# A change to a kernel

A Trainium2 kernel in raw Bass. Each change is traced through the code before it is run; then its result is given, and at the end why.

## The inputs

From the reference program:

~~~python
D_MODEL = 1024
BATCH = 1
SEQ = 1024
DEPTH = 2
GRID_W = 64
CTX_LEN = 256
EPS = 1e-6
NEG_INF = -1e30
HEAD_DIM = 64
N_Q_HEADS = (D_MODEL // 2) // HEAD_DIM
N_KV_HEADS = N_Q_HEADS // 4
Q_GROUP = N_Q_HEADS // N_KV_HEADS
WINDOW = 128
BLOCK = 128
ROPE_BASE = 10000.0
ATT_WIDTH = N_Q_HEADS * HEAD_DIM
KV_WIDTH = N_KV_HEADS * HEAD_DIM
GM_WIDTH = D_MODEL // 2
GM_GROUPS = 8
GM_GROUP_DIM = GM_WIDTH // GM_GROUPS
CHUNK = 128
Q_END = ATT_WIDTH
KV_END = Q_END + 2 * KV_WIDTH
IN_WIDTH = KV_END + 2 * GM_WIDTH
MIX_WIDTH = ATT_WIDTH + GM_WIDTH
POOL_SIZES = (2, 4, 8, 16)
POOL_GROUPS = len(POOL_SIZES)
POOL_GROUP_DIM = D_MODEL // POOL_GROUPS
D_FF_DENSE = 256 * ((8 * D_MODEL // 3 + 255) // 256)
N_EXPERTS = 8
TOP_K = 2
D_FF_EXPERT = 7 * D_MODEL // 2
N_EVEN = (DEPTH + 1) // 2
N_ODD = DEPTH // 2
kernel_name = "hybrid_window_gmlp_pool_moe_dit"
_drawn_inputs = setup_inputs
def setup_inputs(seed: int = 0) -> dict:
    key = jax.random.key(seed)
    ks = jax.random.split(key, 24)
    D = D_MODEL
    f32 = jnp.float32
    nrm = lambda k, shp, s: jax.random.normal(k, shp, f32) * s
    return {
        "x": nrm(ks[0], (BATCH, SEQ, D), 1.0),
        "c": nrm(ks[1], (BATCH, D), 1.0),
        "ctx": nrm(ks[2], (BATCH, CTX_LEN, D), 1.0),
        "c_ctx": nrm(ks[3], (D,), 1.0),
        "w_ada": nrm(ks[4], (DEPTH, D, 6 * D), D ** -0.5),
        "b_ada": nrm(ks[5], (DEPTH, 6 * D), 0.02),
        "w_in": nrm(ks[6], (N_EVEN, D, IN_WIDTH), D ** -0.5),
        "attn_sink": nrm(ks[7], (N_EVEN, N_Q_HEADS), 1.0),
        "gm_gain": 1.0 + nrm(ks[8], (N_EVEN, GM_WIDTH), 0.1),
        "gm_w_s": nrm(ks[9], (N_EVEN, GM_GROUPS, CHUNK, CHUNK), CHUNK ** -0.5),
        "gm_b_s": 1.0 + nrm(ks[10], (N_EVEN, GM_GROUPS, CHUNK), 0.1),
        "w_out": nrm(ks[11], (N_EVEN, MIX_WIDTH, D), MIX_WIDTH ** -0.5),
        "ffn_w_gate": nrm(ks[12], (N_EVEN, D, D_FF_DENSE), D ** -0.5),
        "ffn_w_up": nrm(ks[13], (N_EVEN, D, D_FF_DENSE), D ** -0.5),
        "ffn_w_down": nrm(ks[14], (N_EVEN, D_FF_DENSE, D), D_FF_DENSE ** -0.5),
        "pool_w": nrm(ks[15], (N_ODD, POOL_GROUPS, POOL_GROUP_DIM, POOL_GROUP_DIM), POOL_GROUP_DIM ** -0.5),
        "pool_scale": 1.0 + nrm(ks[16], (N_ODD, D), 0.1),
        "router_w": nrm(ks[17], (N_ODD, D, N_EXPERTS), D ** -0.5),
        "moe_w_gate": nrm(ks[18], (N_ODD, N_EXPERTS, D, D_FF_EXPERT), D ** -0.5),
        "moe_w_up": nrm(ks[19], (N_ODD, N_EXPERTS, D, D_FF_EXPERT), D ** -0.5),
        "moe_w_down": nrm(ks[20], (N_ODD, N_EXPERTS, D_FF_EXPERT, D), D_FF_EXPERT ** -0.5),
        "final_gain": 1.0 + nrm(ks[21], (D,), 0.1),
    }
def setup_inputs(seed=0):
    import zlib
    import numpy as np
    out = dict(_drawn_inputs(seed))
    spreads = {}
    factors = {'attn_sink': 31.127}
    for name, (base, spread) in spreads.items():
        noise = np.random.default_rng([zlib.crc32(name.encode()), seed]).standard_normal(out[name].shape)
        drawn = base * np.exp(spread * noise) if base else spread * noise
        out[name] = __import__('jax').numpy.asarray(drawn.astype(out[name].dtype))
    for name, factor in factors.items():
        out[name] = (out[name] * factor).astype(out[name].dtype)
    return out
~~~

## The kernel

This version passes the check below. Parts that the changes do not touch are left out, as marked.

~~~python
import itertools
from contextlib import ExitStack
import numpy as np
import concourse.bass as bass
from concourse import mybir
P = 128
D = 1024
SEQ = 1024
CTX_LEN = 256
DEPTH = 2
GRID_W = 64
EPS = 1e-6
NEG_INF = -1e30
HEAD = 64
Q_HEADS = D // 2 // HEAD
# ... lines 16 to 30 left out
KD = D // P
# ... lines 32 to 34 left out
FB = CHUNK_FF // P
TOKENS = 512
TILES_PASS = TOKENS // P
EARLY_TILES = 3
ROUND = 16
W_OUT_ROWS = 2
W_OUT_BLOCKS = KD // W_OUT_ROWS
WIDTHS = tuple(range(P, TOKENS + 1, ROUND))
# ... lines 43 to 86 left out
def modulation_phase(nc, mod, dram, keep, first_load):
    F, R = mybir.dt.float32, mybir.dt.float32r
    ACT, ALU = mybir.ActivationFunctionType, mybir.AluOpType
    ctx = ExitStack()
    with ctx:
        def sb(n, s, d=F):
            return ctx.enter_context(nc.sbuf_tensor(f"mod_{n}", s, d))
        def ps(n, s):
            bank = ctx.enter_context(nc.psum_tensor(f"mod_{n}_ps", [P, 512], F))
# ... lines 96 to 121 left out
        turned, whole, rounded, split = sem("turned"), sem("whole"), sem("rounded"), sem("split")
# ... lines 123 to 257 left out
def projection_phase(nc, w_in, w_ada, dram, keep):
    F, R = mybir.dt.float32, mybir.dt.float32r
    ACT, ALU = mybir.ActivationFunctionType, mybir.AluOpType
    ctx = ExitStack()
    with ctx:
        def sb(n, s, d=F):
            return ctx.enter_context(nc.sbuf_tensor(f"proj_{n}", s, d))
        def ps(n, s):
            bank = ctx.enter_context(nc.psum_tensor(f"proj_{n}_ps", [P, 512], F))
# ... lines 267 to 270 left out
        W = 256
        w_hi = [sb(f"w_hi{i}", [P, KD, W], R) for i in range(2)]
# ... lines 273 to 275 left out
        w_lo, raw = zip((keep["w_first_lo"], keep["w_first_raw"]), in_place("w_lo1", [P, KD, W]))
# ... lines 277 to 291 left out
        rounded, split, mm, turned, turned_out, ready, chain, squared = (
            sem(n) for n in ("rounded", "split", "mm", "turned", "turned_out", "ready", "chain", "squared"))
        left = {"dve": sem("left_dve"), "act": sem("left_act")}
        PIECES = ["u0", "u1", "v0", "v1", "q0", "q1", "kv"]
        UNITS = [(i, t) for i, piece in enumerate(PIECES) for t in range(TX + TC if piece == "kv" else TX)]
        who = ["act" if PIECES[i][0] in "uv" else "dve" for i, _ in UNITS]
# ... lines 298 to 307 left out
        def _(sp):
            rows = w_in.rearrange("a (k p) f -> p (a k) f", p=P)
            for i, piece in enumerate(PIECES):
                if i >= 2:
                    sp.wait_ge(mm, last_unit[i - 2] + 1)
                to, done = raw[i % 2], raw_ld[i % 2]
# ... lines 314 to 323 left out
        def _(pe):
# ... lines 325 to 345 left out
            for u, (i, t) in enumerate(UNITS):
# ... lines 347 to 351 left out
                for k in range(KD):
                    wh, wl = w_hi[i % 2][:, k, :], w_lo[i % 2][:, k, :]
# ... lines 354 to 409 left out
        def _(dve):
# ... lines 411 to 450 left out
            for u, (i, t) in enumerate(UNITS):
# ... lines 452 to 479 left out
                parts = roped[n % 2].rearrange("p (h s d f) -> p h s d f", h=2, s=2, d=2)
# ... lines 481 to 500 left out
def attention_phase(nc, sink, w_ada, b_ada, gm, dram, keep):
    F, R = mybir.dt.float32, mybir.dt.float32r
    ACT, ALU, AX = mybir.ActivationFunctionType, mybir.AluOpType, mybir.AxisListType
    ctx = ExitStack()
    with ctx:
# ... lines 506 to 511 left out
        GROUP = Q_HEADS // (KV_WIDTH // HEAD)
# ... lines 513 to 578 left out
        def _(pe):
            def score(s):
                n, h = STEPS[s]
                first, last, at = band(n)
                side = h // GROUP
# ... lines 584 to 607 left out
            def value(g, quarter):
                n, h = STEPS[g * GROUP]
                first, last, _ = band(n)
                side = h // (Q_HEADS // 2)
# ... lines 612 to 765 left out
def mixer_output_phase(nc, gm, ffn_w, dram, keep):
    F, R = mybir.dt.float32, mybir.dt.float32r
    ACT, ALU = mybir.ActivationFunctionType, mybir.AluOpType
    ctx = ExitStack()
    with ctx:
        def sb(n, s, d=F):
            return ctx.enter_context(nc.sbuf_tensor(f"mix_{n}", s, d))
        def ps(n, s):
            bank = ctx.enter_context(nc.psum_tensor(f"mix_{n}_ps", [P, 512], F))
# ... lines 775 to 781 left out
        w_lo = sb("w_lo", [P, KD, D], R)
        w_hi = sb("w_hi", [P, KD, D], R)
        first = ctx.enter_context(nc.sbuf_tensor("mix_first", [VEC_ROWS, 2, P], F, side="right"))
# ... lines 785 to 1044 left out
def pool_phase(nc, pool_scale, router_w, ident, dram, keep):
    F, R = mybir.dt.float32, mybir.dt.float32r
    ACT, ALU = mybir.ActivationFunctionType, mybir.AluOpType
    ctx = ExitStack()
    with ctx:
        def sb(n, s, d=F):
            return ctx.enter_context(nc.sbuf_tensor(f"pool_{n}", s, d))
        def ps(n, s):
            bank = ctx.enter_context(nc.psum_tensor(f"pool_{n}_ps", [P, 512], F))
# ... lines 1054 to 1075 left out
        E = N_EXPERTS
# ... lines 1077 to 1119 left out
        def _(pe):
            def difference(t):
# ... lines 1122 to 1128 left out
                for g in range(G):
                    cols = slice(g * GD, (g + 1) * GD)
                    at = g * GD % 512
                    parts = [(band_hi[:, g, which, :], t)] + [(edge_hi[:, g, 0, :], t - 1)] * (t > 0) + [(edge_hi[:, g, 1, :], t + 1)] * (t < TX - 1)
                    parts = [(matrix, part, tile) for matrix, tile in parts for part in (h_hi, h_lo)]
# ... lines 1134 to 1361 left out
def routing_phase(nc, dram, keep):
    F, I = mybir.dt.float32, mybir.dt.int32
    ACT, ALU, AX = mybir.ActivationFunctionType, mybir.AluOpType, mybir.AxisListType
    ctx = ExitStack()
    with ctx:
        def sb(n, s, d=F):
            return ctx.enter_context(nc.sbuf_tensor(f"route_{n}", s, d))
        def ps(n, s):
            bank = ctx.enter_context(nc.psum_tensor(f"route_{n}_ps", [P, 512], F))
# ... lines 1371 to 1374 left out
        E = N_EXPERTS
        before = sb("before", [P, P])
# ... lines 1377 to 1397 left out
        M = MAX_PASSES_PAD
        started, ended, here, part, counts = (sb(n, [P, M, E]) for n in ("started", "ended", "here", "part", "counts"))
# ... lines 1400 to 1499 left out
            link(dve.tensor_tensor(small["passes"][:, :], small["over"][:, :], small["any"][:, :], ALU.add))
# ... lines 1501 to 1503 left out
            link(dve.tensor_tensor(ended_by[:, :, :], upto[:, :, :], small["passes"][:, :].unsqueeze(1).to_broadcast([P, E, E]),
                                   ALU.mult))
            link(dve.reduce_sum(ends[:, :], ended_by[:, :, :], AX.X))
            link(dve.tensor_tensor(starts[:, :], ends[:, :], small["passes"][:, :], ALU.subtract))
# ... lines 1508 to 1551 left out
            dve.tensor_copy(keep["table"][:, :, :], table_f[0:1, :, :])
# ... lines 1553 to 1556 left out
def output_phase(nc, keep, out):
    F, I = mybir.dt.float32, mybir.dt.int32
    ACT, ALU = mybir.ActivationFunctionType, mybir.AluOpType
    ctx = ExitStack()
    with ctx:
# ... lines 1562 to 1569 left out
        eps_ok, squared, rooted, ready, done, summed, written = (
# ... lines 1571 to 1609 left out
def expert_mlp_phase(nc, name, shape, weights, columns, ident, rows_of, y_rows, table, aside=None, gate_row=None, results=None, y_out=None, x_rows=None, early=None, pooled=None, x2=None, pool_mod=None):
    F, R = mybir.dt.float32, mybir.dt.float32r
    ACT, ALU, AX = mybir.ActivationFunctionType, mybir.AluOpType, mybir.AxisListType
    passes, C = shape
    gate_w, up_w, down_w = weights
    ctx = ExitStack()
    with ctx:
# ... lines 1617 to 1636 left out
        g_hi, u_hi = ([w[:, :, side, :] for w in gu_hi] for side in range(2))
        g_lo, u_lo = ([w[:, :, side, :] for w in gu_lo] for side in range(2))
# ... lines 1639 to 1645 left out
        g_ps = [ps(f"g{f}") for f in range(FB)]
        u_ps = [ps(f"u{f}") for f in range(FB)]
# ... lines 1648 to 1658 left out
        g_split, u_split, d_split = (sem(n) for n in ("g_spl", "u_spl", "d_spl"))
        x_turned, x_rounded, x_whole, x_split = (sem(n) for n in ("x_t", "x_rnd", "x_wh", "x_spl"))
        g_done, u_done, silu_done, h_whole, h_rounded, h_split = (sem(n) for n in ("g_mm", "u_mm", "silu", "h_wh", "h_rnd", "h_spl"))
        halves_added = sem("halves")
        y_done, y_added, y_turned, y_left, y_right = (sem(n) for n in ("y_mm", "y_add", "y_t2", "y_l", "y_r"))
        X_STORED = 16 * (TX - TILES_PASS + TILES_PASS // 2) if early is not None else 0
        gate_loaded = sem("gate_ld") if table is not None else None
        gate_all = y_t[:, 0:2, :].rearrange("p a b -> p (a b)")
        def few(width):
            return table is not None and width == P
# ... lines 1669 to 1673 left out
        def wait_stored(eng, p, t):
            if table is not None or p:
                eng.wait_ge(y_stored[t], p * 16 + S0)
# ... lines 1677 to 1680 left out
        W0, U0, X0, H0, Y0, A0, T0, O0 = 1, 2 * FB, KD, FB, 2 * KD, 4, KD, TILES_PASS
        block = ctx.enter_context(nc.Block())
        def each_pass(eng, body):
            if table is None:
                for p in range(passes):
                    body(p)
                return
            with eng.Fori(0, passes) as p:
                width_no = eng.value_load(table[0:1, 1, bass.ds(p, 1)], min_val=0, max_val=len(WIDTHS))
# ... lines 1690 to 1698 stand in the diff
            counter = nc.alloc_registers(f"{name}_{who}_pass", engines=this)
            chosen = nc.alloc_registers(f"{name}_{who}_width", engines=this)
# ... lines 1701 to 1707 stand in the diff
                with nc.body(node(first, last), valid_engines=this):
                    if last - first > 1:
                        eng.br_cond(width_no <= middle, on_true=node(first, middle), on_false=node(middle + 1, last))
                    else:
                        eng.br_cond(width_no <= first, on_true=node(first, first), on_false=f"{node(first, last)}_else")
# ... lines 1713 to 1742 stand in the diff
        def parity(p, c):
            return (c if table is not None else p * C + c) % 2
        def chunk_pairs(eng, p, first, last, body):
            pairs = (last - first + 1) // 2
            with eng.Fori(0, pairs) as i:
                body(2 * i + first, parity(p, first))
                body(2 * i + first + 1, parity(p, first + 1))
            for c in range(first + 2 * pairs, last + 1):
                body(c, parity(p, c))
        @block.sync
        def _(sp):
# ... lines 1754 to 1757 left out
            def load_in(p, c, par, expert):
                n = p * C + c
                sp.wait_ge(u_done, (n - 1) * FB + U0)
# ... lines 1761 to 1772 left out
            def one_pass(p):
                expert = expert_of(p)
                def step(c, par):
                    load_in(p, c, par, expert)
                    load_down(p, c - 1, 1 - par, expert)
# ... lines 1778 to 1789 left out
        def _(pool):
# ... lines 1791 to 1832 left out
            def one_pass(p):
# ... lines 1834 to 1866 left out
        def _(pe):
            pe.sem_inc(u_done, U0)
            pe.sem_inc(y_done, Y0)
            def turn_rows(p, k):
                if k == 0:
                    if table is not None or p:
                        pe.wait_ge(x_loaded, (p + FETCHED) * TILES_PASS * 16)
                    pe.wait_ge(silu_done, p * C * FB + H0)
                    pe.wait_ge(h_whole, p * C * FB + H0)
# ... lines 1876 to 1881 left out
            def product(bank, wh, wl, moving, width, narrow, start, stop):
                if narrow:
                    out = bank[:, 0:2 * width].rearrange("p (s w) -> p s w", s=2)
                    pe.matmul(out, wh, moving[:, :, 0:width], start=start, stop=False)
                    return pe.matmul(bank[:, 0:width], wl, moving[:, 0, 0:width], start=False, stop=stop)
# ... lines 1887 to 1907 stand in the diff
                pe.wait_ge(y_right, p * TILES_PASS + O0)
                if ready_next:
                    for k in range(4):
                        turn_rows(p + 1, k)
                pe.wait_ge(d_split, n + W0 + 1)
                pe.wait_ge(h_split, (n + 1) * FB + H0)
                for db in range(KD):
                    if ready_next and db < KD - 4:
                        turn_rows(p + 1, db + 4)
                    pe.wait_ge(y_added, n * KD + db - 3 + A0)
                    for f in range(FB):
                        wh, wl = (w[:, f, db * P:(db + 1) * P] for w in (d_hi[par], d_lo[par]))
                        last = product(y_ps[db % 4], wh, wl, h[par][:, f, :, :], width, False, f == 0, f == FB - 1)
                    last.then_inc(y_done, 1)
            def down_packed(p, c, par, width, ready_next=False):
# ... lines 1923 to 1930 left out
                pe.wait_ge(d_split, n + W0 + 1)
                pe.wait_ge(h_split, (n + 1) * FB + H0)
                for db in range(KD):
# ... lines 1934 to 1936 left out
                    for f in range(FB):
                        wh, wl = (w[:, f, db * P:(db + 1) * P] for w in (d_hi[par], d_lo[par]))
# ... lines 1939 to 1943 left out
            def turn_result(p, width):
                tiles = -(-width // P)
                for t in range(tiles):
# ... lines 1947 to 1949 left out
                    for half in range(2):
                        bank = y_ps[(2 * t + half) % 4]
                        if t == 0:
                            pe.wait_ge(y_added, ((p + 1) * C - 1) * KD + (KD if half else 5) + A0)
                        for j in range(4):
                            last = pe.transpose(bank[:, j * P:(j + 1) * P], y_t[:, 4 * half + j, t * P:(t + 1) * P],
# ... lines 1956 to 1977 stand in the diff
                if not (type(c) is int and c == 0):
                    pe.wait_ge(h_split, (n - 1) * FB + H0)
                for f in range(FB):
                    last = pe.transpose(u_ps[par][:, f * P:(f + 1) * P], h_full[:, par, f * P:(f + 1) * P], ident[:, :])
                last.then_inc(g_done, FB)
            def down_few(p, c, par):
                n = p * C + c
                first, final = (type(c) is int and c == at for at in (0, C - 1))
# ... lines 1986 to 1988 left out
                pe.wait_ge(d_split, n + W0 + 1)
                pe.wait_ge(h_split, (n + 1) * FB + H0)
# ... lines 1991 to 2002 left out
                last.then_inc(y_done, KD)
            def pass_of_few(p, load_width):
                def step(c, par):
# ... lines 2006 to 2012 stand in the diff
                leaving = pe.mark_branch_hint_location()
                load_width(p + 1)
# ... lines 2015 to 2024 stand in the diff
                        down_packed(p, c - 1, 1 - par, width)
                    else:
                        down(p, c - 1, 1 - par, width)
                if narrow:
                    step(1, parity(p, 1))
                chunk_pairs(pe, p, 2 if narrow else 1, C - 1, step)
                leaving = pe.mark_branch_hint_location() if table is not None else None
                if narrow:
                    down_packed(p, C - 1, parity(p, C - 1), width, has_next(p))
                else:
                    down(p, C - 1, parity(p, C - 1), width, has_next(p))
# ... lines 2036 to 2047 stand in the diff
            act.sem_inc(y_left, O0)
            def round_up(n, par, raw, hi, loaded, rounded, freed, count):
                act.wait_ge(freed, count)
                act.wait_ge(loaded[par], (n - par) * 8 + 16)
                act.activation(hi[par][:, :, :], raw[par][:, :, :], ACT.Copy).then_inc(rounded, 1)
            def round_g(p, c, par):
                n = p * C + c
                round_up(n, par, raw_g, g_hi, g_loaded, g_rounded, u_done, (n - 1) * FB + U0)
            def round_u(p, c, par):
                n = p * C + c
                round_up(n, par, raw_u, u_hi, u_loaded, u_rounded, u_done, (n - 1) * FB + U0)
# ... lines 2059 to 2061 left out
            def silu(p, c, f, width, narrow):
                n = p * C + c
                if narrow:
                    act.wait_ge(halves_added, 2 * (n * FB + f) + 1)
                    gate = h_full[:, f, 0:width]
                else:
                    act.wait_ge(g_done, n * FB + f + 1)
                    act.wait_ge(h_split, n * FB + f - FB + 1 + H0)
                    gate = g_ps[f][:, 0:width]
                act.activation(h_full[:, f, 0:width], gate, ACT.Silu).then_inc(silu_done, 1)
            def round_hidden(p, c, par, f, width):
                n = p * C + c
                act.wait_ge(h_whole, n * FB + f + 1 + H0)
                act.wait_ge(y_done, (n - 1) * KD + Y0)
                act.activation(h[par][:, f, 0, 0:width], h_full[:, f, 0:width], ACT.Copy).then_inc(h_rounded, 1)
            def ready_tokens(p):
                act.wait_ge(u_done, p * C * FB + U0)
                act.wait_ge(h_split, p * C * FB + H0)
                for k in range(KD):
                    act.wait_ge(x_turned, p * KD + k + 1 + X0)
                    act.wait_ge(x_split, p * KD + k - 1 + 2)
# ... lines 2083 to 2086 left out
            def silu_few(p, c, par):
                act.wait_ge(u_done, (p * C + c + 1) * FB + U0)
                act.activation(h_full[:, par, 0:CHUNK_FF], g_ps[par][:, 0:CHUNK_FF], ACT.Silu).then_inc(silu_done, FB)
            def round_few(p, c, par):
                n = p * C + c
                act.wait_ge(g_done, (n + 1) * FB)
# ... lines 2093 to 2101 stand in the diff
                    round_few(p, c, par)
# ... lines 2103 to 2131 stand in the diff
                    for t in tiles:
                        if t:
                            act.wait_ge(pool_squared, t)
# ... lines 2135 to 2141 left out
                if has_next(p):
                    chunk_pairs(act, p, 0, C - 2, step)
                else:
                    chunk_pairs(act, p, 0, C - 8, step)
                    pooled_squares(range(2))
# ... lines 2147 to 2160 stand in the diff
                        act.wait_ge(y_turned, p * KD + 2 * t + 1 + T0)
                        wait_stored(act, p, t)
                        if table is not None:
                            act.wait_ge(weighed, p + 1)
# ... lines 2165 to 2170 stand in the diff
            round_g(0, 0, 0)
# ... lines 2172 to 2178 stand in the diff
            act.sem_inc(all_stored, 1)
        @block.vector
        def _(dve):
            if table is not None:
                dve.memset(y_t[:, :, :], 0.0).then_inc(y_added, A0)
                dve.wait_ge(y_added, A0)
            else:
                dve.sem_inc(y_added, A0)
            dve.sem_inc(g_split, W0)
            dve.sem_inc(u_split, W0)
            dve.sem_inc(d_split, W0)
            dve.sem_inc(h_whole, H0)
            dve.sem_inc(h_split, H0)
            dve.sem_inc(x_split, 2)
            dve.sem_inc(y_right, O0)
            dve.sem_inc(y_turned, T0)
            def rest(n, par, raw, hi, lo, rounded, split):
                dve.wait_ge(rounded, n + 1)
                dve.tensor_tensor(lo[par][:, :, :], raw[par][:, :, :], hi[par][:, :, :].bitcast(F), ALU.subtract).then_inc(split, 1)
            def rest_g(p, c, par):
                rest(p * C + c, par, raw_g, g_hi, g_lo, g_rounded, g_split)
# ... lines 2200 to 2203 left out
            def add_halves(to, bank, width):
                dve.reduce_sum(to, bank[:, 0:2 * width].rearrange("p (s w) -> p w s", s=2), AX.X).then_inc(halves_added, 1)
            def add_gate(p, c, f, width):
                n = p * C + c
                dve.wait_ge(g_done, n * FB + f + 1)
# ... lines 2209 to 2228 left out
            def take_packed(p, db, width):
                dve.wait_ge(y_done, ((p + 1) * C - 1) * KD + (db | 1) + 1 + Y0)
                dve.tensor_scalar(y_t[:, db, 0:width], packed(db, width), columns[:, 2, db:db + 1], None, ALU.mult)\
                   .then_inc(y_added, 1)
            def add(p, c, db, cols, first=False):
# ... lines 2234 to 2236 left out
                if first:
                    dve.tensor_scalar(y_t[:, db, 0:cols], y_ps[db % 4][:, 0:cols], gate, None, ALU.mult)\
                       .then_inc(y_added, 1)
                else:
                    dve.wait_ge(y_added, (n - 1) * KD + db + 1 + A0)
                    dve.scalar_tensor_tensor(y_t[:, db, 0:cols], y_ps[db % 4][:, 0:cols], gate,
                                             y_t[:, db, 0:cols], ALU.mult, ALU.add).then_inc(y_added, 1)
            def split_tokens(p, k):
                dve.wait_ge(x_rounded, p * KD + k + 1)
                dve.tensor_tensor(x[:, k, 1, :], x_full[:, k % 2, :], x[:, k, 0, :].bitcast(F),
                                  ALU.subtract).then_inc(x_split, 1)
            def whole_few(p, c, par):
                n = p * C + c
                dve.wait_ge(silu_done, (n + 1) * FB + H0)
                gated = h_full[:, par, 0:CHUNK_FF]
                dve.tensor_tensor(gated, gated, g_ps[par][:, CHUNK_FF:2 * CHUNK_FF], ALU.mult).then_inc(h_whole, FB)
            def rest_few(p, c, par):
# ... lines 2254 to 2261 stand in the diff
                    rest_d(p, c, par)
# ... lines 2263 to 2274 stand in the diff
                for half in range(2):
                    cols = slice(half * 512, (half + 1) * 512)
                    dve.wait_ge(weighed, p + 1)
                    last = dve.scalar_tensor_tensor(y_out[:, 0, cols], y_ps[half][:, :], weight_at(0), gate_all[:, cols],
# ... lines 2279 to 2295 stand in the diff
                    whole(p, c, 0, width, narrow)
                    if narrow:
                        add_gate(p, c, 1, width)
                        rest_hidden(p, c, par, 0, width)
                    if rest_next:
                        rest_u(p, c + 1, 1 - par)
                    if narrow:
                        add_up(p, c, 1, width)
                    else:
                        rest_hidden(p, c, par, 0, width)
                    whole(p, c, 1, width, narrow)
                    if share == 1:
                        dve.wait_ge(y_turned, p * KD + T0)
                        if early is not None and p == 0:
                            for stored in early["x_st"]:
                                dve.wait_ge(stored, X_STORED)
                    if share:
                        for db in range(2):
                            add(p, c - 1, db, width, share == 1)
                    rest_hidden(p, c, par, 1, width)
                    if share:
                        for db in range(2, 5):
                            add(p, c - 1, db, width, share == 1)
                    rest_d(p, c, par)
# ... lines 2320 to 2326 stand in the diff
                    dve.scalar_tensor_tensor(row, row, pooled["early_rstd"][:, t:t + 1], pool_scale, ALU.mult, ALU.mult)\
                       .then_inc(pool_scaled, 1)
                    dve.wait_ge(pool_scaled, t + 1)
                    dve.tensor_tensor(row, row, pool_shift, ALU.add).then_inc(pool_h, 1)
                if has_next(p):
                    chunk_pairs(dve, p, 2, C - 2, step)
                else:
                    chunk_pairs(dve, p, 2, C - 4, step)
# ... lines 2335 to 2339 left out
                    modulate_pooled(0)
                    modulate_pooled(1)
                    chunk_pairs(dve, p, C - 3, C - 2, step)
# ... lines 2343 to 2349 stand in the diff
                    if has_next(p):
                        split_tokens(p + 1, db)
                    if narrow:
                        take_packed(p, db, width)
# ... lines 2354 to 2359 stand in the diff
                    wait_stored(dve, p, t)
                    if table is not None:
                        dve.wait_ge(weighed, p + 1)
# ... lines 2363 to 2368 stand in the diff
            if table is not None:
                for k in range(KD):
                    split_tokens(0, k)
            else:
# ... lines 2373 to 2379 stand in the diff
    for name, shape, dtype in (("pool_mod", [4, D], F), ("x2", [SEQ, D], F), ("x3", [SEQ + TOKENS, D], F),
                               ("xn", [SEQ + TOKENS, D], F)):
        dram[name] = nc.dram_tensor(f"scratch_{name}", shape, dtype).ap()
    outer = ExitStack()
    with outer:
# ... lines 2385 to 2398 left out
            "table": sb(outer, "table", [1, 2, MAX_PASSES_PAD], I),
# ... lines 2400 to 2406 left out
        with left:
            keep["attn_cols"] = left.enter_context(nc.sbuf_tensor("attn_cols", [P, 4, KD], F))
            keep["c_silu"] = left.enter_context(nc.sbuf_tensor("c_silu", [P, 2, KD], F))
            with right:
                with tokens_side:
# ... lines 2412 to 2414 left out
                    keep["w_first_lo"] = tokens_side.enter_context(nc.sbuf_tensor("w_first_lo", [P, KD, CHUNK_FF], R))
# ... lines 2416 to 2496 left out
        class results:
# ... lines 2498 to 2511 left out
            def finish_rows(pool):
                ALU = mybir.AluOpType
                tiles, square, gain = keep["out_early"][:, 0:2, :], keep["out_early"][:, 2, :], keep["out_gain"]
                mean, guess, part = (keep["out_norm"][:, i * TX:(i + 1) * TX] for i in range(3))
# ... lines 2516 to 2587 left out
    for name, table in constants().items():
# ... lines 2589 to 2593 left out
~~~

## The check

Each version is built for the chip and then run in the instruction-level simulator with its race detector on. The run must end, and the outputs must be finite and agree with the reference within bounds. A version can fail by a data race, a semaphore race, a deadlock, NaN or inf, wrong values, a read of memory that it has not written, or a refusal by the build. The simulator fills memory that was never written with NaN and refuses most reads of bytes that still belong to an earlier tile.

## Change 1, to the kernel above

~~~diff
--- before.py
+++ after.py
@@ -1690,9 +1690,10 @@
                 with eng.If(width_no > 0):
                     body(p)
                     eng.nop()
-        def each_width(eng, who, body):
+        def each_width(eng, who, begin, body, entered):
             if table is None:
                 for p in range(passes):
+                    begin(p, TOKENS, False)
                     body(p, TOKENS, False, lambda follows: None)
                 return
             this = bass.OrderedEngineSet([eng.engine])
@@ -1701,7 +1702,11 @@
             head, tail, end = (f"{name}_{who}_{at}" for at in ("head", "tail", "end"))
             def node(first, last):
                 return f"{name}_{who}_widths_{first}_{last}"
-            def tree(first, last):
+            def program(k):
+                return f"{name}_{who}_program_{k}"
+            def this_pass():
+                return nc.snap(counter, min_val=0, max_val=passes)
+            def tree(first, last, width_no):
                 if first == last:
                     return
                 middle = (first + last) // 2
@@ -1713,30 +1718,31 @@
                 if last - first == 1:
                     with nc.body(f"{node(first, last)}_else", valid_engines=this):
                         eng.br(node(last, last))
-                tree(first, middle)
-                tree(middle + 1, last)
+                tree(first, middle, width_no)
+                tree(middle + 1, last, width_no)
             def load_width(p):
                 nc.regs_mov(chosen, eng.value_load(table[0:1, 1, bass.ds(p, 1)], min_val=0, max_val=len(WIDTHS)))
             nc.regs_mov(counter, 0)
             load_width(0)
-            nc.br(head, engines=this)
+            eng.br(head).branch_hint(entered)
+            for k, width in enumerate(WIDTHS):
+                with nc.body(program(k + 1), valid_engines=this):
+                    leaving = body(this_pass(), width, 2 * width <= TOKENS, load_width)
+                    eng.br(tail).branch_hint(leaving)
             with nc.body(tail, valid_engines=this):
                 nc.regs_add(counter, counter, 1)
                 nc.br(head, engines=this)
             with nc.body(head, valid_engines=this):
-                p = nc.snap(counter, min_val=0, max_val=passes)
                 width_no = nc.snap(chosen, min_val=0, max_val=len(WIDTHS))
                 eng.br_cond(width_no <= 0, on_true=f"{end}_far", on_false=node(1, len(WIDTHS)))
-                tree(1, len(WIDTHS))
+                tree(1, len(WIDTHS), width_no)
+                for k, width in enumerate(WIDTHS):
+                    with nc.body(node(k + 1, k + 1), valid_engines=this):
+                        entering = eng.mark_branch_hint_location()
+                        begin(this_pass(), width, 2 * width <= TOKENS)
+                        eng.br(program(k + 1)).branch_hint(entering)
                 with nc.body(f"{end}_far", valid_engines=this):
                     eng.br(end)
-                for k, width in enumerate(WIDTHS):
-                    with nc.body(node(k + 1, k + 1), valid_engines=this):
-                        leaving = body(p, width, 2 * width <= TOKENS, load_width)
-                        if leaving is None:
-                            eng.br(tail)
-                        else:
-                            eng.br(tail).branch_hint(leaving)
             nc.switch_bb(end)
         def has_next(p):
             return table is not None or p + 1 < passes
@@ -1887,21 +1893,21 @@
                 pe.matmul(bank[:, 0:width], wh, moving[:, 0, 0:width], start=start, stop=False)
                 pe.matmul(bank[:, 0:width], wh, moving[:, 1, 0:width], start=False, stop=False)
                 return pe.matmul(bank[:, 0:width], wl, moving[:, 0, 0:width], start=False, stop=stop)
-            def hidden(p, c, par, width, narrow):
+            def hidden_side(p, c, par, width, narrow, f, side):
                 n = p * C + c
-                if type(c) is int and c == 0:
-                    pe.wait_ge(x_split, (p + 1) * KD + 2)
-                for f in range(FB):
-                    for bank, w_hi, w_lo, split, freed, done in (
-                            (g_ps[f], g_hi[par], g_lo[par], g_split, silu_done, g_done),
-                            (u_ps[f], u_hi[par], u_lo[par], u_split, h_whole, u_done)):
-                        if f == 0:
-                            pe.wait_ge(split, n + W0 + 1)
-                        pe.wait_ge(freed, n * FB + f - FB + 1 + H0)
-                        for k in range(KD):
-                            wh, wl = (w[:, k, f * P:(f + 1) * P] for w in (w_hi, w_lo))
-                            last = product(bank, wh, wl, x[:, k, :, :], width, narrow, k == 0, k == KD - 1)
-                        last.then_inc(done, 1)
+                bank, w_hi, w_lo, split, freed, done = (
+                    (g_ps[f], g_hi[par], g_lo[par], g_split, silu_done, g_done),
+                    (u_ps[f], u_hi[par], u_lo[par], u_split, h_whole, u_done))[side]
+                if f == 0:
+                    pe.wait_ge(split, n + W0 + 1)
+                pe.wait_ge(freed, n * FB + f - FB + 1 + H0)
+                for k in range(KD):
+                    wh, wl = (w[:, k, f * P:(f + 1) * P] for w in (w_hi, w_lo))
+                    last = product(bank, wh, wl, x[:, k, :, :], width, narrow, k == 0, k == KD - 1)
+                last.then_inc(done, 1)
+            def hidden(p, c, par, width, narrow, parts=range(2 * FB)):
+                for part in parts:
+                    hidden_side(p, c, par, width, narrow, part // 2, part % 2)
             def down(p, c, par, width, ready_next=False):
                 n = p * C + c
                 pe.wait_ge(y_left, p * TILES_PASS + O0)
@@ -1956,22 +1962,20 @@
                                                 ident[:, :])
                         final = t == tiles - 1 and half == 1
                         last.then_inc(y_turned, KD - (2 * tiles - 1) if final else 1)
-            def hidden_few(p, c, par):
+            def hidden_few(p, c, par, sides=(0, 1)):
                 n = p * C + c
-                early = type(c) is int and c < 2
-                if early and c == 0:
-                    pe.wait_ge(x_split, (p + 1) * KD + 2)
-                if not early:
+                if not (type(c) is int and c < 2):
                     pe.wait_ge(h_whole, (n - 1) * FB + H0)
-                for side, split in enumerate((g_split, u_split)):
-                    pe.wait_ge(split, n + W0 + 1)
+                for side in sides:
+                    pe.wait_ge((g_split, u_split)[side], n + W0 + 1)
                     bank = g_ps[par][:, side * CHUNK_FF:(side + 1) * CHUNK_FF]
                     for k in range(KD):
                         wh, wl = (w[par][:, k, side, :] for w in (gu_hi, gu_lo))
                         pe.matmul(bank, x[:, k, 0, 0:P], wh, start=(k == 0), stop=False)
                         pe.matmul(bank, x[:, k, 0, 0:P], wl, start=False, stop=False)
                         last = pe.matmul(bank, x[:, k, 1, 0:P], wh, start=False, stop=(k == KD - 1))
-                last.then_inc(u_done, FB)
+                if 1 in sides:
+                    last.then_inc(u_done, FB)
             def turn_few(p, c, par):
                 n = p * C + c
                 pe.wait_ge(h_whole, (n + 1) * FB + H0)
@@ -2006,7 +2010,7 @@
                     hidden_few(p, c, par)
                     down_few(p, c - 1, 1 - par)
                     turn_few(p, c, par)
-                hidden_few(p, 0, parity(p, 0))
+                hidden_few(p, 0, parity(p, 0), (1,))
                 turn_few(p, 0, parity(p, 0))
                 step(1, parity(p, 1))
                 chunk_pairs(pe, p, 2, C - 1, step)
@@ -2015,10 +2019,18 @@
                 down_few(p, C - 1, parity(p, C - 1))
                 pe.sem_inc(y_turned, KD)
                 return leaving
+            def begun(narrow):
+                return 2 if narrow else 1
+            def begin_pass(p, width, narrow):
+                pe.wait_ge(x_split, (p + 1) * KD + 2)
+                if few(width):
+                    hidden_few(p, 0, parity(p, 0), (0,))
+                else:
+                    hidden(p, 0, parity(p, 0), width, narrow, range(begun(narrow)))
             def one_pass(p, width, narrow, load_width):
                 if few(width):
                     return pass_of_few(p, load_width)
-                hidden(p, 0, parity(p, 0), width, narrow)
+                hidden(p, 0, parity(p, 0), width, narrow, range(begun(narrow), 2 * FB))
                 def step(c, par):
                     hidden(p, c, par, width, narrow)
                     if narrow:
@@ -2036,12 +2048,13 @@
                 load_width(p + 1)
                 turn_result(p, width)
                 return leaving
+            entered = pe.mark_branch_hint_location() if table is not None else None
             if early is None:
                 for k in range(KD):
                     turn_rows(0, k)
             else:
                 pe.sem_inc(x_turned, KD)
-            each_width(pe, "pe", one_pass)
+            each_width(pe, "pe", begin_pass, one_pass, entered)
         @block.scalar
         def _(act):
             act.sem_inc(silu_done, H0)
@@ -2093,9 +2106,14 @@
                 act.wait_ge(y_done, (n - 1) * KD + Y0)
                 act.activation(h[par][:, :, 0, 0:P], u_ps[par][:, 0:CHUNK_FF].rearrange("p (f q) -> p f q", f=FB), ACT.Copy)\
                    .then_inc(h_rounded, FB)
+            def begin_pass(p, width, narrow):
+                if few(width):
+                    act.wait_ge(y_turned, p * KD + T0)
+                    act.dma_start(gate_all, gate_row.partition_broadcast(P)).then_inc(gate_loaded, 16)
+                elif table is not None:
+                    act.sem_inc(gate_loaded, 16)
+                round_g(p, 1, parity(p, 1))
             def pass_of_few(p, load_width):
-                act.wait_ge(y_turned, p * KD + T0)
-                act.dma_start(gate_all, gate_row.partition_broadcast(P)).then_inc(gate_loaded, 16)
                 def step(c, par, round_next=True):
                     silu_few(p, c, par)
                     round_d(p, c, par)
@@ -2103,29 +2121,28 @@
                     if round_next:
                         round_g(p, c + 2, par)
                         round_u(p, c + 2, par)
-                round_g(p, 1, parity(p, 1))
                 round_u(p, 1, parity(p, 1))
                 for c in range(C):
                     step(c, parity(p, c), c < C - 1)
                 ready_tokens(p + 1)
                 load_width(p + 1)
+                leaving = act.mark_branch_hint_location()
                 act.wait_ge(y_right, (p + 1) * TILES_PASS + O0)
                 act.sem_inc(y_left, TILES_PASS)
+                return leaving
             def one_pass(p, width, narrow, load_width):
                 if few(width):
                     return pass_of_few(p, load_width)
-                if table is not None:
-                    act.sem_inc(gate_loaded, 16)
-                def step(c, par, round_next=True):
-                    if round_next:
-                        round_g(p, c + 1, 1 - par)
+                def step(c, par, up_next=True, gate_after=True):
                     silu(p, c, 0, width, narrow)
-                    if round_next:
+                    if up_next:
                         round_u(p, c + 1, 1 - par)
                     round_hidden(p, c, par, 0, width)
                     silu(p, c, 1, width, narrow)
                     round_hidden(p, c, par, 1, width)
                     round_d(p, c, par)
+                    if gate_after:
+                        round_g(p, c + 2, par)
                 def pooled_squares(tiles):
                     act.wait_ge(pool_x_ld, TILES_PASS * 16)
                     act.wait_ge(y_stored[1], 16)
@@ -2147,14 +2164,16 @@
                     chunk_pairs(act, p, C - 7, C - 6, step)
                     pooled_squares(range(2, TILES_PASS))
                     pooled_roots()
-                    chunk_pairs(act, p, C - 5, C - 2, step)
-                step(C - 1, parity(p, C - 1), has_next(p))
-                leaving = act.mark_branch_hint_location() if table is not None else None
+                    chunk_pairs(act, p, C - 5, C - 4, step)
+                    step(C - 3, parity(p, C - 3))
+                    step(C - 2, parity(p, C - 2), gate_after=False)
+                step(C - 1, parity(p, C - 1), has_next(p), gate_after=has_next(p) and table is None)
                 if has_next(p):
                     ready_tokens(p + 1)
                 else:
                     act.wait_ge(pool_h, TILES_PASS)
                 load_width(p + 1)
+                leaving = act.mark_branch_hint_location() if table is not None else None
                 tiles = -(-width // P)
                 for t in range(TILES_PASS):
                     if t < tiles:
@@ -2165,6 +2184,7 @@
                         act.activation(y_out[:, t, 0:D // 2], y_ps[2 * t % 4][:, :], ACT.Copy, scale=weight_at(t))\
                            .then_inc(y_left, TILES_PASS - tiles + 1 if t == tiles - 1 else 1)
                 return leaving
+            entered = act.mark_branch_hint_location() if table is not None else None
             if table is None:
                 act.sem_inc(x_whole, KD)
                 act.sem_inc(x_rounded, KD)
@@ -2172,7 +2192,7 @@
             round_u(0, 0, 0)
             if table is not None:
                 ready_tokens(0)
-            each_width(act, "act", one_pass)
+            each_width(act, "act", begin_pass, one_pass, entered)
             ran = passes if table is None else act.value_load(table[0:1, 0, 15:16], min_val=1, max_val=passes)
             for t in range(TILES_PASS):
                 act.wait_ge(y_stored[t], ran * 16 + S0 - 16 if table is not None else (passes - 1) * 16)
@@ -2254,8 +2274,13 @@
                 dve.wait_ge(h_rounded, (p * C + c + 1) * FB)
                 dve.tensor_tensor(h[par][:, :, 1, 0:P], u_ps[par][:, 0:CHUNK_FF].rearrange("p (f q) -> p f q", f=FB),
                                   h[par][:, :, 0, 0:P].bitcast(F), ALU.subtract).then_inc(h_split, FB)
+            def begin_pass(p, width, narrow):
+                if narrow and not few(width):
+                    dve.sem_inc(y_added, (C - 1) * KD)
+                elif table is not None:
+                    dve.sem_inc(halves_added, 2 * C * FB)
+                rest_g(p, 1, parity(p, 1))
             def pass_of_few(p, load_width):
-                dve.sem_inc(halves_added, 2 * C * FB)
                 def step(c, par, rest_next=True):
                     whole_few(p, c, par)
                     rest_u(p, c + 1, 1 - par)
@@ -2263,12 +2288,12 @@
                     rest_few(p, c, par)
                     if rest_next:
                         rest_g(p, c + 2, par)
-                rest_g(p, 1, parity(p, 1))
                 chunk_pairs(dve, p, 0, C - 2, step)
                 step(C - 1, parity(p, C - 1), False)
                 for k in range(KD):
                     split_tokens(p + 1, k)
                 load_width(p + 1)
+                leaving = dve.mark_branch_hint_location()
                 dve.wait_ge(y_done, (p + 1) * C * KD + Y0)
                 dve.wait_ge(gate_loaded, (p + 1) * 16)
                 dve.wait_ge(y_stored[0], p * 16 + S0)
@@ -2279,17 +2304,14 @@
                                                     ALU.mult, ALU.mult)
                 last.then_inc(y_right, TILES_PASS)
                 dve.sem_inc(y_added, C * KD)
+                return leaving
             def one_pass(p, width, narrow, load_width):
                 if few(width):
                     return pass_of_few(p, load_width)
-                if narrow:
-                    dve.sem_inc(y_added, (C - 1) * KD)
-                elif table is not None:
-                    dve.sem_inc(halves_added, 2 * C * FB)
-                def step(c, par, share=0 if narrow else 2, rest_next=True):
+                def step(c, par, share=0 if narrow else 2, rest_next=True, gate_next=True):
                     if narrow:
                         add_gate(p, c, 0, width)
-                    if rest_next:
+                    if rest_next and gate_next:
                         rest_g(p, c + 1, 1 - par)
                     if narrow:
                         add_up(p, c, 0, width)
@@ -2320,7 +2342,7 @@
                     if share:
                         for db in range(5, KD):
                             add(p, c - 1, db, width, share == 1)
-                step(0, parity(p, 0), 0)
+                step(0, parity(p, 0), 0, gate_next=False)
                 step(1, parity(p, 1), 0 if narrow else 1)
                 def modulate_pooled(t):
                     row = pool_h_in[:, t, :]
@@ -2343,7 +2365,6 @@
                     modulate_pooled(2)
                     modulate_pooled(3)
                 step(C - 1, parity(p, C - 1), 0 if narrow else 2, has_next(p))
-                leaving = dve.mark_branch_hint_location() if table is not None else None
                 if narrow:
                     dve.wait_ge(y_turned, p * KD + T0)
                 for db in range(KD):
@@ -2354,6 +2375,7 @@
                     else:
                         add(p, C - 1, db, width)
                 load_width(p + 1)
+                leaving = dve.mark_branch_hint_location() if table is not None else None
                 tiles = -(-width // P)
                 for t in range(tiles):
                     dve.wait_ge(y_turned, p * KD + 2 * t + 2 + T0)
@@ -2363,6 +2385,7 @@
                     dve.tensor_scalar(y_out[:, t, D // 2:D], y_ps[(2 * t + 1) % 4][:, :], weight_at(t), None, ALU.mult)\
                        .then_inc(y_right, TILES_PASS - tiles + 1 if t == tiles - 1 else 1)
                 return leaving
+            entered = dve.mark_branch_hint_location() if table is not None else None
             if table is not None:
                 rest_g(0, 0, 0)
                 rest_u(0, 0, 0)
@@ -2373,7 +2396,7 @@
                 dve.sem_inc(x_split, KD)
                 rest_g(0, 0, 0)
                 rest_u(0, 0, 0)
-            each_width(dve, "dve", one_pass)
+            each_width(dve, "dve", begin_pass, one_pass, entered)
 def backbone(nc, a, tables, out):
     F, R, I = mybir.dt.float32, mybir.dt.float32r, mybir.dt.int32
     dram = dict(tables)
~~~

### Trace

1. Hunks in order.
- `each_width` gains `begin` and `entered`. The leaf nodes run `begin` and branch to `program(k)`, and the programs precede `tail` and `head`.
- PE `hidden` is split into `hidden_side` parts (`g_ps`, `u_ps`, `g_done`, `u_done`). `hidden_few` gains `sides`. The `x_split` wait moves to the PE `begin_pass`.
- ACT `begin_pass` takes the gate DMA or `sem_inc(gate_loaded, 16)`, plus `round_g(p, 1, ...)`.
- ACT `step` rounds gate chunk c+2 at its end instead of c+1 at its start (`g_hi`, `raw_g`, `g_rounded`), and the tail calls change.
- DVE `begin_pass` takes the `y_added` or `halves_added` increments and `rest_g(p, 1, ...)`. `step(0)` gets `gate_next=False`.
- Hint marks and the `each_width` calls change.

2. Do the new control-flow bodies execute in the right order? The prologue ends with `eng.br(head)`. The head compares `width_no`, a leaf runs `begin`, then `eng.br(program(k + 1))`. The program ends in `eng.br(tail)`, and the tail adds one and branches to head. Inside a program, `load_width(p + 1)` changes `chosen`, but `p` is a fresh snap of `counter`, which changes only in tail. Width 0 leaves through `{end}_far` before any `begin`. With `table is None` the loop simply calls `begin(p, TOKENS, False)` and then `body` for each p. `begin` therefore runs in every dense pass, not only the first.

3. PE parts. For a non-narrow width, `begun` is 1: part 0 (f=0, gate) runs in begin, and parts 1, 2, 3 are u0, g1, u1. For narrow, parts 0 and 1 go first, then 2 and 3. With FB=2 this is the old order g0, u0, g1, u1, and each part keeps its `freed` wait. The split wait at f == 0 is made for both sides. `x_split >= (p + 1) * KD + 2` precedes part 0. PE MATMULs start and complete in program order, by the Trainium skill on the TensorE. This order stands.

4. PE few path. Side 0 fills `g_ps[par][:, 0:256]` in begin, and side 1 fills columns 256:512 in the body. `u_done` is raised by FB only when side 1 is included. For c=0 that happens once, in the `(1,)` call; later chunks use both sides in one call. The group for the gate half closes (`stop` at k == KD - 1) before the second group's start clears the bank bits, so no partial sum is lost.

5. ACT gate rounding with a table: D_FF_EXPERT = 3584 gives C=14. Prologue: g chunk 0. Begin: 1. `chunk_pairs(act, p, 0, C - 2, step)` covers c=0..12 and rounds 2..14, where 14 is the next pass's chunk 0, on parity 0. `step(13)` has `gate_after=False`, since `table is None` is false. The next begin rounds n=15. Every chunk is rounded once. In the few path, steps 0..12 round 2..14 and the next begin rounds 15. The DVE few path matches: begin takes 1, steps 0..12 take 2..14.

6. ACT gate rounding in the dense call. D_FF_DENSE = 256*11, so C=11. 1024 tokens over TOKENS=512 give two passes, and parity is n % 2. Pass 0:
- prologue `round_g(0, 0, 0)`: n=0, `g_rounded` 1;
- begin `round_g(0, 1, 1)`: n=1, `g_rounded` 2;
- steps c=0..9 round c+2: n=2..11, `g_rounded` 12;
- `step(10, ..., gate_after=has_next(p) and table is None)`: has_next(0) is 0+1<2, true, and the table is None, so `round_g(0, 12, 0)` runs: n=12, `g_rounded` 13.

Pass 1 begin then runs `round_g(1, 1, parity(1, 1))`: n = 11 + 1 = 12 again, par 0, `g_rounded` 14. Is that line guarded? In the ACT `begin_pass` it stands after the if/elif, at function level, so it is not. Gate chunk 12 is rounded twice.

7. Does DVE mirror the doubling? Begin(0): rest 1. `step(0)` has `gate_next=False`. Steps 1..9 take 2..10, and `step(10)` with `rest_next=True` takes 11. Begin(1): rest 12. `step(0)` takes none, and pass 1's step 1 takes 13. DVE treats each n once, so the second rounding is surplus.

8. Does the surplus block? Its waits are `u_done >= 11*2+4 = 26` and `loaded[0] >= 12*8+16 = 112`, the same values the first one met. It proceeds at once and writes `g_hi[0]` again from `raw_g[0]`.

9. What orders that second write against DVE's rest of chunk 12? DVE waits `g_rounded >= 13`, which the first rounding satisfies. It then reads `hi[0]` and `raw[0]` and writes `lo[0]`. Between its two roundings ACT does `ready_tokens(1)` and its half of the pass 0 evacuation. DVE meanwhile does its own half and enters `begin_pass`. Nothing in ACT's second `round_up` waits on `g_split` or on any DVE result for n=12, and DVE waits for no 14 before rest 12. ACT's write of `g_hi[0]` and DVE's read of it are therefore unordered in both directions. Whether `gu_lo` lies in place over the raw buffer is in the omitted lines; if it does, ACT could also read already subtracted values. The `g_hi` conflict needs no such alias.

10. Follow the count onward. DVE's rest of n=13 waits `g_rounded >= 14`, which the duplicate supplies. The true rounding of chunk 13 into `g_hi[1]` brings 15, at ACT's pass 1 step 0. DVE may read `g_hi[1]` before or during that write, and the offset persists through pass 1. This is a second unordered pair, and stale residuals could also give wrong values. All `g_rounded` increments come from ACT in program order, so this is a miscounted hand-over rather than rival incrementers.

11. Last dense pass: steps 0..3, 4..5, 6..7 and 8 round up to n offset 10; steps 9 and 10 have `gate_after` false. No overrun there. The surplus arises only at the pass 0 to pass 1 seam.

12. DVE's moved increments. Narrow widths outside the few path raise `y_added` by 13*KD in begin, the others raise `halves_added` by 2*C*FB, and the dense pass raises neither. Each was formerly the first action of the body on the same engine, so the totals are unchanged. The ACT gate DMA keeps its `y_turned` wait in front. These moves hold.

13. Weighing: the forecast is a failure in the dense MLP at the seam between its two passes. The duplicate rounding of chunk 12 rewrites `g_hi[0]` with no order against the DVE subtraction, on every schedule. The off-by-one on `g_rounded` then adds the race on `g_hi[1]` and possibly wrong numbers. No printed wait makes a hang. The race detector should speak first.

Verdict before the run: it fails with a data race (chance of passing: 4 in 100).

### Result

The version failed with a data race.

~~~text
RaceCondition: Single-core race (core 0)
READ(ffn_gu_hi0) without proper synchronization with prior op WRITE(ffn_gu_hi0) which is Activation instruction #504, but this READ is only synchronized with Activation instructions through #501.
Prior Instruction I-7808 : ACT Activation wait:S[ffn_g_ld0]>=112 out=[dt.float32r@ffn_gu_hi0_set:[[4096, 128], [512, 8], [1, 256]]] in=[dt.float32@ffn_first_raw_2933_set:[[4096, 128], [512, 8], [1, 256]], 0, 1, 0] func=ActivationFunctionType.Copy  update:S[ffn_g_rnd]++1
Current Instruction I-8447 : DVE TensorTensor wait:S[ffn_g_rnd]>=13 out=[dt.float32r@ffn_gu_lo0_set:[[4096, 128], [512, 8], [1, 256]]] in=[dt.float32@ffn_first_raw_2933_set:[[4096, 128], [512, 8], [1, 256]], dt.float32@ffn_gu_hi0_set:[[4096, 128], [512, 8], [1, 256]]] op=AluOpType.subtract  update:S[ffn_g_spl]++1
~~~

## Why change 1 failed

Another version passed the same check. Against the failing version:

~~~diff
--- before.py
+++ after.py
@@ -2167,7 +2167,7 @@
                     chunk_pairs(act, p, C - 5, C - 4, step)
                     step(C - 3, parity(p, C - 3))
                     step(C - 2, parity(p, C - 2), gate_after=False)
-                step(C - 1, parity(p, C - 1), has_next(p), gate_after=has_next(p) and table is None)
+                step(C - 1, parity(p, C - 1), has_next(p), gate_after=False)
                 if has_next(p):
                     ready_tokens(p + 1)
                 else:
~~~

The dense call rounds gate chunk 12 twice. With C=11 and `table is None`, pass 0 ends with `gate_after=has_next(p) and table is None`, which is true. `round_g(p, c + 2, par)` therefore rounds n=12 and brings `g_rounded` to 13. `begin_pass` of pass 1 then runs `round_g(p, 1, parity(p, 1))`, which is n=11+1=12 again, into the same `g_hi[0]`.

DVE handles chunk 12 once. Its `dve.wait_ge(rounded, n + 1)` asks for 13, met by the first rounding, so nothing orders its read with the second write. The message shows this: load wait 112 = 12*8+16, and DVE wait 13. I-7808 is the second rounding: the wait of 13 covers the first one, and the message says that the read is ordered only with Activation instructions through #501, while this write is #504.

The rule comes from the code and the message: a count orders only the increments it needs. The repair sets `gate_after=False`, so `begin_pass` alone rounds chunk 12. That cures the fault and also restores the count. In the starting kernel each step of the dense call rounded only c+1, so no chunk came twice.

A chip could give wrong values. The surplus also meets the wait of 14 for chunk 13 before its true rounding into `g_hi[1]`, so DVE may subtract stale or half-written values. The Trainium skill's overview says engines synchronize only through semaphores. Not run on a chip.

The trace in hindsight. The forecast was right. Step 6 decided it by counting `g_rounded` across the seam between the two dense passes; steps 7 to 9 paired the surplus write with the DVE read. The message confirms 112 and 13.

Steps 3 to 6 took FB=2 and a chunk width of 256 from left-out lines; the printed access pattern confirms 256. Step 9's doubt whether `gu_lo` lies over the raw buffer stays open, as the message prints two names and no addresses. Step 10's second race, on `g_hi[1]`, was not reported because the run stopped first; the passing version does not have it, since the surplus increment is gone.

To carry over. When a prefetch is moved from inside a step to a new pass prologue and the end of the previous step, list the chunk numbers that each engine handles across the seam between passes, for every mode of the shared code. Each chunk must be produced once, and the producer's count must match the consumer's wait.
